# A change to a kernel

A Trainium2 kernel in raw Bass. Each change is traced through the code before it is run; then its result is given, and at the end why.

## The inputs

From the reference program:

~~~python
D_MODEL = 1024
BATCH = 1
SEQ = 256
DEPTH = 1
D_RNN = 1024
RNN_BLOCKS = 8
RNN_BW = D_RNN // RNN_BLOCKS
CONV_W = 4
LRU_C = 8.0
N_HEADS = 8
HEAD_DIM = 128
D_ATTN = N_HEADS * HEAD_DIM
MOBA_BLOCK = 256
MOBA_TOPK = 3
Q_CHUNK = 32
N_BRANCH = 2
D_FF = 2816
FFN_CONV_W = 3
D_IN = 2 * D_RNN + 3 * D_ATTN + N_BRANCH * D_MODEL
EPS = 1e-6
NEG = -1e30
ROPE_THETA = 10000.0
BLOCK = 128
HEAD_DIM_2 = 64
SWA_HEADS = 8
SWA_KV_HEADS = 2
SWA_GROUP = SWA_HEADS // SWA_KV_HEADS
WINDOW = 128
MLA_HEADS = 8
MLA_NOPE_DIM = 64
MLA_ROPE_DIM = 32
MLA_V_DIM = 64
MLA_QK_DIM = MLA_NOPE_DIM + MLA_ROPE_DIM
Q_LORA_RANK = 384
KV_LORA_RANK = 256
D_FF_2 = -(-8 * D_MODEL // (3 * 256)) * 256
IN_SIZES = [
    SWA_HEADS * HEAD_DIM_2,
    SWA_KV_HEADS * HEAD_DIM_2,
    SWA_KV_HEADS * HEAD_DIM_2,
    Q_LORA_RANK,
    KV_LORA_RANK,
    MLA_ROPE_DIM,
    D_MODEL,
    D_MODEL,
]
IN_WIDTH = int(sum(IN_SIZES))
IN_OFFSETS = [int(v) for v in np.cumsum(IN_SIZES)[:-1]]
def setup_inputs(seed=0):
    out = dict(first_inputs(seed))
    for name, value in second_inputs(seed + 1).items():
        if name != "x":
            out[name + "_2"] = value
    return out
def setup_inputs(seed=0):
    import zlib
    import numpy as np
    out = dict(_drawn_inputs(seed))
    spreads = {}
    factors = {'norm1_g': 6.286,
     'conv_b': 3.466,
     'b_r': 8.0,
     'b_i': 8.0,
     'q_norm_g': 8.0,
     'k_norm_g': 8.0,
     'norm2_g': 3.353,
     'ffn_conv_b': 8.0,
     'mix_norm_g_2': 8.0,
     'swa_sinks_2': 165.083,
     'q_norm_g_2': 8.0,
     'kv_norm_g_2': 8.0,
     'ffn_norm_g_2': 13.455,
     'final_norm_g_2': 23.969}
    for name, (base, spread) in spreads.items():
        noise = np.random.default_rng([zlib.crc32(name.encode()), seed]).standard_normal(out[name].shape)
        drawn = base * np.exp(spread * noise) if base else spread * noise
        out[name] = __import__('jax').numpy.asarray(drawn.astype(out[name].dtype))
    for name, factor in factors.items():
        out[name] = (out[name] * factor).astype(out[name].dtype)
    return out
~~~

## The kernel

This version passes the check below. Parts that the changes do not touch are left out, as marked.

~~~python
import numpy as np
import concourse.bass as bass
from concourse import mybir
from contextlib import ExitStack
P = 128
SEQ = 256
HALVES = SEQ // P
D = 1024
KD = D // P
FF = 2816
FT = FF // P
HEADS = 8
SLAB = 2048
WIDE = SLAB // KD
RING = 3
# ... lines 16 to 19 left out
FKW = 3
D_IN2 = 3488
SEQ_COLS = 1440
QLAT, KVLAT = 384, 256
OFF_KA, OFF_VA, OFF_QL, OFF_KVL, OFF_KR = 512, 640, 768, 1152, 1408
MLA_D, NOPE, ROPE, VD = 96, 64, 32, 64
# ... lines 26 to 30 left out
def slab_plan():
    plan = [("w_in", "strip", (0, i)) for i in range(2)]
    plan += [("w_in", "cols", WIDE * i) for i in range(2, 8)]
    plan += [("w_ri", "blocks", 0)]
    plan += [("w_in", "strip", (2 * WIDE * (4 + i // 2), i % 2)) for i in range(12)]
    plan += [("w_in", "strip", (2 * WIDE * (10 + i // 2), i % 2)) for i in range(8)]
    plan += [(w, "strip", (2 * WIDE * (i // 2), i % 2)) for w in ("w_proj_rnn", "w_proj_attn") for i in range(4)]
    plan += [("w_out", "cols", WIDE * i) for i in range(4)]
    ffn1 = len(plan)
# ... lines 40 to 46 stand in the diff
    plan += [("w_out_2", "cols", WIDE * i) for i in range(4)]
    ffn2 = len(plan)
    plan += [("ffn2", "loop", i) for i in range(3 * (FF // WIDE))]
    return plan, ffn1, ffn2
PLAN, FFN1, FFN2 = slab_plan()
# ... lines 52 to 55 left out
S2_SEQ, S2_GA, S2_UQ, S2_UKV, S2_GB = FFN1 + 33, FFN1 + 39, FFN1 + 43, FFN1 + 45, FFN1 + 46
# ... lines 57 to 59 left out
HEAD, CHUNK = 192, SEQ + 2 * WIDE
# ... lines 61 to 78 left out
def gate_strip(s):
    if S_GATE <= s < S_PR:
        return (s - S_GATE) // 2
    if S2_GA <= s < S2_UQ:
        return (s - S2_GA) // 2
    if S2_GB <= s < S2_OSWA:
        return 2 + (s - S2_GB) // 2
    return None
# ... lines 87 to 93 stand in the diff
        if kind == "loop":
            if s in (FFN1, FFN2):
                groups += [(s, i, "dve") for i in range(2 * STEPS)]
        elif kind == "blocks":
# ... lines 98 to 111 left out
GROUPS = group_plan()
GROUP_OF = {(s, i): g for g, (s, i, _) in enumerate(GROUPS)}
def bank_plan():
    banks, last, before = [], {}, []
# ... lines 116 to 127 left out
        elif s in (S2_OSWA + 1, S2_OMLA + 1):
# ... lines 129 to 137 left out
BANK, BEFORE = bank_plan()
def emptied(g):
    who = GROUPS[g][2]
    return who, sum(1 for x in GROUPS[:g + 1] if x[2] == who)
# ... lines 142 to 149 stand in the diff
PAIR_PV = {3: 0, 4: 1, 6: 2, 8: 3, 10: 4, 11: 5, 12: 6, 13: 7}
def pairs_at(s):
    return tuple(table.get(s - S2_GA) for table in (PAIR_TURN, PAIR_TURN_LATE, PAIR_S, PAIR_PT, PAIR_PV))
def early_att(s):
    return S_GATE < s < S_PA or S2_GA < s < S2_OUT
# ... lines 155 to 158 left out
def pair(p):
    return HEADS + p + 1
def program(nc, t):
    f32, f32r = mybir.dt.float32, mybir.dt.float32r
    ALU, ACT, AX = mybir.AluOpType, mybir.ActivationFunctionType, mybir.AxisListType.X
    with ExitStack() as ctx:
        def sb(name, shape, dt=f32):
            return ctx.enter_context(nc.sbuf_tensor(name, shape, dt))
        def sem(name):
            return ctx.enter_context(nc.semaphore(name))
# ... lines 169 to 178 left out
        XA = sb("xa", [P, SLAB])
        GG = sb("gg", [P, SLAB])
        VV = sb("vv", [P, SLAB])
        QK = sb("qk", [P, 2 * SLAB])
        qkT = sb("qkT", [P, 2, 2, SEQ])
# ... lines 184 to 189 left out
        ident = sb("ident", [P, P])
# ... lines 191 to 197 left out
        ropeB = sb("ropeB", [P, 2, HALVES, 16])
        krr = sb("krr", [P, HALVES, ROPE])
# ... lines 200 to 225 left out
        xa = XA[:, :].rearrange("p (k n) -> p k n", k=KD)
        gg = GG[:, :].rearrange("p (k n) -> p k n", k=KD)
        q_s = QK[:, 0:SLAB].rearrange("p (h d) -> p h d", h=HALVES)
        k_s = QK[:, SLAB:2 * SLAB].rearrange("p (h d) -> p h d", h=HALVES)
        v_s = VV[:, :].rearrange("p (h d) -> p h d", h=HALVES)
# ... lines 231 to 248 stand in the diff
        actf = QK[:, 2048:2560].rearrange("p (m n) -> p m n", m=2)
        act_parts = [tuple(a[:, 2 * i:2 * i + 2, :] for a in pairs[1]) for i in range(2)]
        fing = XA[:, 0:D]
        outp = GG[:, :].rearrange("p (h d) -> p h d", h=HALVES)
        pp = [ctx.enter_context(nc.psum_tensor(f"pp{i}", [P, 2, 512], f32)) for i in range(4)]
        ps = [pp[i // 2][:, i % 2, :] for i in range(8)]
# ... lines 255 to 257 left out
        PST, PSS, PSPT, PSPV, PSA, PSB = ps[2], (ps[3], ps[7]), (ps[4], ps[6]), ps[5], ps[6], ps[7]
# ... lines 259 to 264 left out
        def bank_halves(g):
            return ps[BANK[g]][:, :].rearrange("p (m n) -> p m n", m=2)
        def merged_bank(i):
# ... lines 268 to 274 stand in the diff
        PSCQ = (ps[3], ps[4], ps[3])
        soft = (sm, pr)
        def sums_bank(n):
            return PSA if n == 0 else ps[3]
        first_in = [sem(f"first_in{i}") for i in range(len(FIRST_PIECES) + 2)]
        in_misc, in_fing, out_done = sem("in_misc"), sem("in_fing"), sem("out_done")
        raw_in = [sem(f"raw_in{i}") for i in range(RING)]
        hi_ready, lo_ready, down_used = sem("hi_ready"), sem("lo_ready"), sem("down_used")
        group_done = sem("group_done")
        bank_free = {"act": sem("bank_free_act"), "dve": sem("bank_free_dve")}
        act_step, dve_step, pool_step = sem("act_step"), sem("dve_step"), sem("pool_step")
        dve_loop = [sem("dve_loop0"), sem("dve_loop1")]
        sp_exp, consts, tap0 = sem("sp_exp"), sem("consts"), sem("conv_tap0")
        pool_small, first_used, dve_hi = sem("pool_small"), sem("first_used"), sem("dve_hi")
        sp_in, sp_ready = sem("sp_in"), sem("sp_ready")
        x_ready, first_hi, first_lo, row_T = sem("x_ready"), sem("first_hi"), sem("first_lo"), sem("rstd_row_T")
        h_hi, h_lo, sq_ready, ssum, rms_root, rstd_ready, rms_root2, rstd2_ready = (sem(n) for n in (
            "h_hi", "h_lo", "sq_ready", "ssum", "rms_root", "rstd_ready", "rms_root2", "rstd2_ready"))
        sq_fold = sem("sq_fold")
        xa_ready, xa_hi, xa_lo = sem("xa_ready"), sem("xa_hi"), sem("xa_lo")
        g_ready = sem("g_ready")
        t_ready, sqt_ready, ya_ready, ya_hi, ya_lo = (
            sem(n) for n in ("t_ready", "sqt_ready", "ya_ready", "ya_hi", "ya_lo"))
        head_sq, head_sums = sem("head_squares"), sem("head_sums")
        qk_ss, qk_scaled, v_ready = sem("qk_ss"), sem("qk_scaled"), sem("v_ready")
        aT, aTe, aS, aM, aE, aN, aPT, aPTe, aPV, aH, aL = (sem(n) for n in (
            "att_T", "att_T_out", "att_S", "att_max", "att_exp", "att_norm", "att_PT", "att_PT_out",
            "att_PV", "yb_hi", "yb_lo"))
        merged, m_hi, m_lo = sem("merged"), sem("m_hi"), sem("m_lo")
# ... lines 304 to 310 stand in the diff
        rows_out, rows_T = sem("rows_out"), sem("rows_T")
        down_bank, fin_sq, fin_part, fin_root, fin_r, y_gained, y_scaled, y_ready = (sem(n) for n in (
            "down_bank", "fin_sq", "fin_part", "fin_root", "fin_r", "y_gained", "y_scaled", "y_ready"))
# ... lines 314 to 317 left out
        def used_value(s):
# ... lines 319 to 321 left out
            if base <= s < base + 3 * STEPS:
# ... lines 323 to 326 left out
                j, kind = divmod(i - 2, 3)
# ... lines 328 to 342 left out
        def _(sp_eng):
# ... lines 344 to 349 left out
            def load_at(s, slot):
                e.wait_ge(lo_ready, s - RING + 1)
                e.dma_start(raw[slot][:, :], t["slabs"][bass.ds(s, 1)].rearrange("o p n -> p (o n)")).then_inc(
# ... lines 353 to 362 left out
            for i, (c0, c1) in enumerate(FIRST_PIECES):
                cols = slice(HEAD + CHUNK * c0 if c0 else 0, HEAD + CHUNK * c1)
                e.dma_start(FIRST[:, cols], t["first"][:, cols]).then_inc(first_in[i], 16)
            for i in range(2):
                cols = slice(1024 * i, 1024 * i + 1024)
                e.dma_start(raw[2][:, cols], t["slabs"][2][:, cols]).then_inc(first_in[len(FIRST_PIECES) + i], 16)
            for s in range(RING, 2 * RING):
                load(s)
            e.dma_start(ident[:, :], t["ident"]).then_inc(in_misc, 16)
            e.dma_start(masks[:, :, :], t["masks"]).then_inc(in_misc, 16)
            for c in range(2):
                e.dma_start(ropeA[:, c], t["rope_a"][c].rearrange("(h p) d -> p h d", p=P)).then_inc(in_misc, 16)
                e.dma_start(ropeB[:, c], t["rope_b"][c].rearrange("(h p) d -> p h d", p=P)).then_inc(in_misc, 16)
# ... lines 376 to 381 left out
            def gains():
                e.wait_ge(m_lo, 8)
                e.dma_start(fing, t["final_norm_g"].rearrange("(a n) -> a n", a=1).to_broadcast([P, D])).then_inc(
# ... lines 385 to 392 left out
        def _(e):
# ... lines 394 to 398 left out
            def hi(slot, raw_v, used):
                e.wait_ge(raw_in[slot], raw_v)
                if used:
                    e.wait_ge(*used)
                e.activation(whi[slot][:, :], raw[slot][:, :], ACT.Copy).then_inc(hi_ready, 1)
# ... lines 404 to 406 left out
            def free_bank(ins):
                ins.then_inc(bank_free["act"], 1)
            def norm_hi(n, gains, h_dst, chunks):
                for c in chunks:
                    e.wait_ge(*x_value(n, c))
                    e.activation(h_dst[:, c, :], X[:, c, :], ACT.Copy, scale=gains[:, c:c + 1]).then_inc(h_hi, 1)
# ... lines 413 to 420 left out
            def att(step):
                u = unit_of(step)
                if u is not None:
                    b = u % 2
                    e.wait_ge(aT, u + 1)
# ... lines 426 to 428 left out
                    e.activation(kT[:, b, :], PST[:, SEQ:2 * SEQ], ACT.Copy, scale=qkg[:, :]).then_inc(aTe, 1)
                u = unit_of(step - LAG_PT)
                if u is not None:
# ... lines 432 to 434 left out
                    e.activation(pT[:, u % 2, :], PSPT[u % 2][:, 0:3 * P], ACT.Copy).then_inc(aPTe, 1)
                u = unit_of(step - LAG_PV)
                if u is not None:
                    e.wait_ge(aPV, u + 1)
                    e.activation(pairs[2][0][:, u, :], PSPV[:, 0:SEQ], ACT.Copy).then_inc(aH, 1)
                u = unit_of(step - LAG_E)
                if u is not None:
# ... lines 442 to 444 left out
                    for h, cols in ((0, slice(0, P)), (1, slice(P, 3 * P))):
                        ins = e.activation(pr[:, u % 3, cols], sm[:, u % 2, cols], ACT.Exp,
                                           bias=nb[:, u % 3, h:h + 1], scale=cq[:, 0, h, u:u + 1],
                                           accum_out=sums[:, u % 3, h:h + 1])
                    ins.then_inc(aE, 1)
# ... lines 450 to 461 stand in the diff
                e.activation(pT[:, :, :].rearrange("p u n -> p (u n)"), PSPT2[:, 0:6 * P], ACT.Copy).then_inc(aPTe, 1)
            def pair_hi(p):
                e.wait_ge(aPV, pair(p))
                e.activation(pairs[2][0][:, p, :], PSPV2, ACT.Copy).then_inc(aH, 1)
            def pair_exp(p):
                e.wait_ge(aM, pair(p))
# ... lines 468 to 478 left out
            def hi_part(dst, src, done):
                e.activation(dst, src, ACT.Copy).then_inc(hi_ready if done else first_hi, 1)
# ... lines 481 to 487 left out
            for i in range(2):
                squares(0, 2 + i)
                cols = slice(1024 * i, 1024 * i + 1024)
# ... lines 491 to 497 left out
            def xa_parts(s):
                e.wait_ge(xa_ready, s + 1)
                e.activation(pairs[1][0][:, 2 * s:2 * s + 2, :], xa[:, 2 * s:2 * s + 2, :], ACT.Copy).then_inc(xa_hi, 1)
            for s in range(S_XR, S_G):
                e.wait_ge(bank_free["dve"], s + 1)
# ... lines 503 to 515 left out
            for s in range(S_G, S_RI):
# ... lines 517 to 519 left out
                e.wait_ge(bank_free["dve"], s + 1)
                e.activation(gg[:, 2 * i:2 * i + 2, :], gg[:, 2 * i:2 * i + 2, :], ACT.Gelu_apprx_tanh).then_inc(g_ready, 1)
            for i in range(8):
                g = GROUP_OF[(S_RI, i)]
                e.wait_ge(group_done, g + 1)
                for m in range(2):
                    blk = 2 * (i % 4) + m
                    dst = (T0 if i < 4 else T1)[:, blk, :]
# ... lines 528 to 540 left out
            def evac_strip(s, dst, col):
                g = GROUP_OF[(s, 0)]
                width = strip_width(s)
# ... lines 544 to 560 left out
            for s in range(S_Q, S_GATE):
                pre(s + 3)
                which, i = divmod(s - S_Q, 4)
                dst = (q_s, k_s, v_s)[which]
# ... lines 565 to 610 left out
            def ffn(which, base, n0, func):
                g_up = GROUP_OF[(base, 0)]
                free0 = emptied(g_up)[1]
                def cross(j, i, dst, banks):
                    e.wait_ge(group_done, j * 2 + (g_up + i + 1))
                    e.activation(dst, banks[:, :, SEQ:2 * SEQ], ACT.Copy).then_inc(f_cross, 1)
                def post(j, pre_a, pre_b, pre_c, last=False):
# ... lines 618 to 633 left out
                    e.activation(act_parts[last][0], actf, ACT.Copy).then_inc(f_hi, 1)
# ... lines 635 to 647 left out
            def rows(c, h):
                e.wait_ge(down_bank, 2 * c + h + 1)
                e.activation(outp[:, h, 512 * c:512 * c + 512], ps[2 + 2 * h + c][:, :], ACT.Copy).then_inc(rows_out, 1)
# ... lines 651 to 669 left out
            e.wait_ge(bank_free["act"], U2_FREE[5])
# ... lines 671 to 675 left out
            e.activation(r2[:, 0, :], ss2[:, 0, :], ACT.Sqrt, bias=epst[:, :], scale=1.0 / QLAT)
            e.activation(r2[:, 1, :], ss2[:, 1, :], ACT.Sqrt, bias=epst[:, :], scale=1.0 / KVLAT).then_inc(cq_ss, 1)
            def cq_parts(r):
                e.wait_ge(cq_T, r + 1)
# ... lines 680 to 700 stand in the diff
                    pre(s + 2)
                if s == S2_UKV:
                    pair_exp(PAIR_S[S2_UQ + 1 - S2_GA])
# ... lines 704 to 758 left out
            e.activation(outp[:, 1, 0:512], outp[:, 1, 0:512], ACT.Copy, scale=finr[:, 1:2]).then_inc(y_scaled, 1)
# ... lines 760 to 762 left out
        def _(e):
# ... lines 764 to 868 left out
            for i in range(2):
                cols = slice(1024 * i, 1024 * i + 1024)
# ... lines 871 to 942 left out
            for s in range(S_Q, S_GATE):
# ... lines 944 to 955 left out
                if s == S_V + 1:
# ... lines 957 to 963 left out
                    for h in range(HALVES):
                        kk = k_s[:, h, :].rearrange("p (n d) -> p n d", n=HEADS)
# ... lines 966 to 970 left out
            def branch(s, h, quarters=False):
# ... lines 972 to 977 left out
                dst = gate_half(strip, h)
# ... lines 979 to 985 left out
                for q in range(2):
                    last = e.scalar_tensor_tensor(dst[:, q, :], dst[:, q, :], 1.0, bank_halves(g)[:, q, :], ALU.add,
# ... lines 988 to 1040 left out
            def ffn(which, base, n0, n):
# ... lines 1042 to 1055 left out
                def post(j, pre_a, pre_b, pre_c, last=False):
                    state[0] = 0
                    dst = upn[:, :, FKW - 1:] if which == 1 else cv
# ... lines 1059 to 1114 left out
            def rope_queries(a):
                if a == 0:
                    e.wait_ge(in_misc, 16 * 7)
                    e.wait_ge(bank_free["act"], U2_FREE[1])
                src = u2[:, :, 256 * a:256 * a + 256].rearrange("p h (n d) -> p h n d", n=4)
                dst = q_r[:, :, :].rearrange("p h (n b d) -> p h b n d", b=2, d=64)[:, :, a]
# ... lines 1121 to 1130 left out
                e.tensor_tensor(dst[:, :, :, 32:64], t2, t3, ALU.add).then_inc(rope_q, 1)
# ... lines 1132 to 1150 left out
                                           pcol[:, QLG + c:QLG + c + 1],
                                           pairs[1][0][:, c, :].bitcast(f32), ALU.mult,
                                           ALU.subtract).then_inc(cq_lo, 1)
# ... lines 1154 to 1165 stand in the diff
                    pair_norm(normal)
                if s == S2_UKV:
                    kv_evac(0)
# ... lines 1169 to 1219 left out
            def out_bank(h, c):
                cols = slice(512 * c, 512 * c + 512)
                e.scalar_tensor_tensor(outp[:, h, cols], ps[2 + 2 * h + c][:, :], finr[:, h:h + 1],
                                       fing[:, cols], ALU.mult, ALU.mult).then_inc(y_ready, 1)
# ... lines 1224 to 1227 left out
            e.tensor_tensor(outp[:, 1, 0:512], ps[4][:, :], fing[:, 0:512], ALU.mult).then_inc(y_gained, 1)
# ... lines 1229 to 1231 left out
        def _(e):
# ... lines 1233 to 1240 left out
            e.wait_ge(group_done, GROUP_OF[(S_RI, 7)] + 1)
# ... lines 1242 to 1253 left out
            def rotate(src1, src2, dst1, dst2, cos, sin, n, w, done=None):
                def t3(i):
                    return rope_p[:, i, 0:n * w].rearrange("p (n w) -> p n w", n=n)
                c = cos.unsqueeze(1).to_broadcast([P, n, w])
                s_ = sin.unsqueeze(1).to_broadcast([P, n, w])
                e.tensor_tensor(t3(0), src1, c, ALU.mult)
                e.tensor_tensor(t3(1), src2, s_, ALU.mult)
                e.tensor_tensor(t3(2), src2, c, ALU.mult)
                link(e.tensor_tensor(t3(3), src1, s_, ALU.mult))
                link(e.tensor_tensor(dst1, t3(0), t3(1), ALU.subtract))
                ins = e.tensor_tensor(dst2, t3(2), t3(3), ALU.add)
                if done:
                    ins.then_inc(done, 1)
                    e.wait_ge(done, 1)
                else:
                    link(ins)
            e.wait_ge(in_misc, 16 * 7)
            e.wait_ge(bank_free["act"], U2_FREE[3])
            for h in range(HALVES):
                src = u2[:, h, OFF_KA:OFF_KA + P].rearrange("p (n d) -> p n d", n=2)
                dst = k_r[:, h, :].rearrange("p (n d) -> p n d", n=2)
                rotate(src[:, :, 0:32], src[:, :, 32:64], dst[:, :, 0:32], dst[:, :, 32:64],
                       ropeA[:, 0, h, :], ropeA[:, 1, h, :], 2, 32, rope_ka if h else None)
            e.wait_ge(bank_free["act"], U2_FREE[5])
            for h in range(HALVES):
# ... lines 1279 to 1294 stand in the diff
                e.matmul(out, lhs[0], rhs[0], start=first, stop=False, skip_group_check=True)
                if between:
                    between()
                e.matmul(out, lhs[0], rhs[1], start=False, stop=False, skip_group_check=True)
                return e.matmul(out, lhs[1], rhs[0], start=False, stop=last, skip_group_check=True)
            def bank_ready(g):
                s, i = GROUPS[g][:2]
# ... lines 1302 to 1308 stand in the diff
            def weights(slot, k, cols, width):
                return tuple(w[slot][:, width * k:width * (k + 1)][:, cols] for w in (whi, wlo))
            def always(k):
                pass
            def feature_tiles(out, slot, kk, width, act, tiles, k0=0, ready=always):
                for k in range(kk):
                    ready(k)
                    for n, (c, o) in enumerate(tiles):
                        ins = three(out[:, o:o + SEQ], weights(slot, k, slice(c, c + P), width),
                                    (act[0][:, k0 + k, :], act[1][:, k0 + k, :]), n == 0 and k == 0, k == kk - 1)
                return ins
            def feature_pairs(out, slot, ready, act=ACT2):
                for k in range(KD):
                    ready(k)
                    w = [weights(slot, k, slice(P * m, P * m + P), WIDE) for m in range(2)]
                    for m in range(2):
                        e.matmul(out[:, m, :], w[m][0], act[:, k, :], start=k == 0, stop=False, skip_group_check=True)
                    for m in range(2):
# ... lines 1327 to 1339 stand in the diff
                width = strip_width(s)
                if half == 0 and strip >= 2:
                    e.wait_ge(bank_free["act"], emptied(GROUP_OF[(s - 3, 0)])[1])
# ... lines 1343 to 1361 left out
            def att(step):
                u = unit_of(step)
                if u is not None:
                    if u >= 1:
                        e.wait_ge(aTe, u)
# ... lines 1367 to 1373 left out
                    ins.then_inc(aT, 1)
                u = unit_of(step - LAG_S)
                if u is not None:
                    e.wait_ge(aTe, u + 1)
# ... lines 1378 to 1380 left out
                    if u == 1:
                        e.wait_ge(bank_free["act"], emptied(GROUP_OF[(S_GATE - 3, 0)])[1])
# ... lines 1383 to 1403 left out
            def pair_turn(p):
                e.wait_ge(aTe, pair(p) - 1)
                if p == 0:
# ... lines 1407 to 1437 stand in the diff
                e.wait_ge(aL, pair(p) - 1)
                if p == 0:
# ... lines 1440 to 1445 left out
            def pair_values(p):
                e.wait_ge(aPTe, pair(p))
                for h, mine, keys in ((0, slice(0, SEQ), slice(0, SEQ)), (1, slice(P, SEQ), slice(SEQ, 3 * P))):
                    for i in range(2):
# ... lines 1450 to 1454 left out
                        ins = e.matmul(PSPV2[64 * i:64 * i + 64, mine], v, pT[:, i, keys], start=h == 0, stop=h == 1,
                                       skip_group_check=True)
                ins.then_inc(aPV, 1)
            def pairs_first(s):
# ... lines 1459 to 1464 stand in the diff
                _, turn, scores, probs, _ = pairs_at(s)
                if turn is not None:
                    pair_turn(turn)
                if scores is not None:
                    pair_scores(scores)
                if probs is not None:
# ... lines 1471 to 1509 left out
            def slab(s, act, layout="feature", ready=always, hook=None):
                if s > 2:
                    e.wait_ge(lo_ready, s + 1)
                slot = s % RING
                kind = PLAN[s][1]
# ... lines 1515 to 1521 left out
                for i in range(n):
# ... lines 1523 to 1525 left out
                    def at(k, i=i):
# ... lines 1527 to 1543 left out
                    elif out_slab(s) is not None:
                        ins = feature_pairs(out_pair(s), slot, at, ACT0)
                    elif layout == "feature" and kind == "cols":
                        ins = feature_tiles(out, slot, KD, WIDE, act, [(0, 0), (P, SEQ)], ready=at)
# ... lines 1548 to 1559 stand in the diff
                    slot, last = k // 4, k == KD - 1
                    tiles = [(ps[m // 2][:, SEQ * (m % 2):SEQ * (m % 2) + SEQ],
                              weights(slot, k % 4, slice(P * m, P * m + P), 512)) for m in range(4)]
                    e.wait_ge(h_hi, k + 1)
                    e.wait_ge(*((hi_ready, slot + 1) if k % 4 == 3 else (first_hi, k - k // 4) if k else (dve_hi, 1)))
# ... lines 1565 to 1570 left out
                    e.wait_ge(*((lo_ready, slot + 1) if k % 4 == 3 else (first_lo, k - k // 4 + 1)))
# ... lines 1572 to 1581 left out
            for s in range(S_XR + 2, FFN1):
# ... lines 1583 to 1590 left out
                if s == S_V:
                    e.wait_ge(in_misc, 16 * 7)
                    e.wait_ge(rstd_ready, 1)
                    e.wait_ge(bank_free["act"], emptied(GROUP_OF[(S_RI, 7)])[1])
                    e.matmul(PST[:, 8:8 + HEADS], ones[0:1, :], rowt[:, :], start=True, stop=True).then_inc(sink_T, 1)
                ready = {
# ... lines 1597 to 1614 left out
            def ffn(which, base, n, n0):
# ... lines 1616 to 1654 left out
                def step(j, first=False):
                    s = j * 3 + (base - 1)
                    for i in range(2):
                        wide(j, s + i, (base + 2 + i) % RING, i,
                             lambda: e.wait_ge(bank_free["dve"], (j - 1) * 2 + (free0 + i)))
# ... lines 1660 to 1679 left out
            for s in range(S2_SEQ, FFN2):
                ready = {
                    S2_SEQ: lambda k: (rows_turn(1) if k == 2 else None, e.wait_ge(h_lo, 2 * KD + k + 1)),
                    S2_SEQ + 1: lambda k: e.wait_ge(h_lo, 2 * KD + k + 1),
                    S2_UQ: lambda k: e.wait_ge(cq_lo, k + 1),
                    S2_UKV: lambda k: e.wait_ge(cq_lo, 3 + k + 1),
                    S2_OSWA: lambda k: e.wait_ge(aL, pair(k)),
                    S2_OMLA: lambda k: e.wait_ge(aL, pair(4 + k)),
# ... lines 1688 to 1695 left out
def packed_slab(s, inputs):
    def rows(w, k):
        return w.reshape(k, P, -1).transpose(1, 0, 2)
    name, kind, arg = PLAN[s]
    if kind == "blocks":
        parts = [rows(np.asarray(inputs[w])[0], KD) for w in ("w_r", "w_i")]
        return np.concatenate(parts, axis=1).reshape(P, -1)
    if kind == "loop":
        up, gate, down = (n + ("" if name == "ffn1" else "_2") for n in ("w_up", "w_gate", "w_down"))
        if arg < 2:
            name, kind, arg = (up, gate)[arg], "cols", 0
        else:
# ... lines 1708 to 1711 left out
            name, kind, arg = (up, gate)[which], "cols", WIDE * (j + 1)
    w = np.asarray(inputs[name])[0]
    if kind == "swa":
        w = w[:, arg:arg + 512].reshape(2, 4, 64, 512).transpose(0, 2, 1, 3)
        return w.reshape(P, -1)
    if kind == "strip":
        col, half = arg
# ... lines 1719 to 1726 stand in the diff
        out[s, :, 0:slab_columns(s)] = packed_slab(s, inputs)
    return out
_INS = ['swa_sinks_2', 'final_norm_g_2']
# ... lines 1730 to 1738 left out
def constants():
# ... lines 1740 to 1742 left out
    before = np.where(k > q, 0.0, NEG)
    masks = np.stack([np.concatenate([causal, 0 * causal, causal], 1),
                      np.concatenate([causal, before, causal], 1)], 1).astype(np.float32)
    def rope(dim):
# ... lines 1747 to 1767 left out
~~~

## The check

Each version is built for the chip and then run in the instruction-level simulator with its race detector on. The run must end, and the outputs must be finite and agree with the reference within bounds. A version can fail by a data race, a semaphore race, a deadlock, NaN or inf, wrong values, a read of memory that it has not written, or a refusal by the build. The simulator fills memory that was never written with NaN and refuses most reads of bytes that still belong to an earlier tile.

## Change 1, to the kernel above

~~~diff
--- before.py
+++ after.py
@@ -40,7 +40,7 @@
     plan += [("ffn1", "loop", i) for i in range(3 * (FF // WIDE))]
     plan += [("w_in_2", "strip", (2 * WIDE * (i // 2), i % 2)) for i in range(6)]
     plan += [("w_in_2", "strip", (SEQ_COLS + 2 * WIDE * (i // 2), i % 2)) for i in range(4)]
-    plan += [("w_uq_2", "rows3", 0), ("w_uq_2", "rows3", QLAT), ("w_ukv_2", "rows2", 0)]
+    plan += [("w_uq_2", "nope", 0), ("w_uq_2", "rope", 0), ("w_ukv_2", "kv", 0)]
     plan += [("w_in_2", "strip", (SEQ_COLS + 2 * WIDE * (i // 2), i % 2)) for i in range(4, 8)]
     plan += [("w_o_swa_2", "swa", 512 * i) for i in range(2)]
     plan += [("w_o_mla_2", "rows4", 512 * i) for i in range(2)]
@@ -87,7 +87,7 @@
 def slab_columns(s):
     if PLAN[s][1] == "strip":
         return 4 * strip_width(s)
-    return 3 * QLAT if PLAN[s][1] == "rows3" else SLAB
+    return {"nope": 3 * HEADS * NOPE, "rope": 3 * HEADS * ROPE}.get(PLAN[s][1], SLAB)
 def group_plan():
     groups = []
     for s, (_, kind, _) in enumerate(PLAN):
@@ -142,8 +142,9 @@
 LAG_S, LAG_E, LAG_N, LAG_PT, LAG_PV = 1, 2, 3, 4, 5
 def steps_at(s):
     return [s - S_GATE] if S_GATE <= s < S_PR + LAG_PV else []
-PAIR_TURN = {1: 0, 2: 1, 3: 2, 8: 4, 9: 5, 10: 6, 11: 7}
+PAIR_TURN = {1: 0, 2: 1, 3: 2}
 PAIR_TURN_LATE = {4: 3}
+ROPE_K_TURN, ROPE_Q_TURN = 3, 8
 PAIR_S = {1: 0, 2: 1, 3: 2, 5: 3, 8: 4, 9: 5, 10: 6, 11: 7}
 PAIR_PT = {2: 0, 3: 1, 5: 2, 7: 3, 9: 4, 10: 5, 11: 6, 12: 7}
 PAIR_N = {2: 0, 3: 1, 4: 2, 9: 4, 10: 5, 11: 6, 12: 7}
@@ -231,18 +232,17 @@
         rnn_t = pr[:, :, :].rearrange("p a n -> p (a n)")[:, 0:4 * SEQ].rearrange("p (a n) -> p a n", a=4)
         rnn_sq = sm[:, :, :].rearrange("p a n -> p (a n)")[:, 0:2 * SEQ].rearrange("p (a n) -> p a n", a=2)
         rope_t, rope_p = T1[:, 0:4, :], T1[:, 4:8, :]
-        def kv_parts(bank, h, c):
-            src = bank[:, :].rearrange("p (n d) -> p n d", n=4)
-            return ((kf[:, h, 4 * c:4 * c + 4, 0:NOPE], src[:, :, 0:NOPE]),
-                    (vb[:, h, 4 * VD * c:4 * VD * c + 4 * VD].rearrange("p (n d) -> p n d", n=4), src[:, :, NOPE:P]))
+        def nope_parts(dst, bank, c):
+            src = bank[:, :].rearrange("p (m n) -> p m n", m=2)
+            return [(dst[0:NOPE, 4 * c + r:4 * c + r + 3:2, :], src[NOPE * r:NOPE * r + NOPE, :, :]) for r in range(2)]
         u2 = QK[:, 0:HALVES * SEQ_COLS].rearrange("p (h d) -> p h d", h=HALVES)
         vb = QK[:, HALVES * SEQ_COLS:HALVES * SEQ_COLS + HALVES * HEADS * VD].rearrange(
             "p (h d) -> p h d", h=HALVES)
         q_r = VV[:, 0:1024].rearrange("p (h d) -> p h d", h=HALVES)
         k_r = VV[:, 1024:1280].rearrange("p (h d) -> p h d", h=HALVES)
-        qb = XA[:, 0:HALVES * HEADS * MLA_D].rearrange("p (h n d) -> p h n d", h=HALVES, n=HEADS)
-        qbf = XA[:, 0:HALVES * HEADS * MLA_D].rearrange("p (h d) -> p h d", h=HALVES)
-        kf = GG[:, 0:HALVES * HEADS * MLA_D].rearrange("p (h n d) -> p h n d", h=HALVES, n=HEADS)
+        q_m = XA[:, :].rearrange("p (n t) -> p n t", n=HEADS)
+        k_m = GG[:, :].rearrange("p (n t) -> p n t", n=HEADS)
+        qrr = qkT[:, 1, :, :]
         upn = QK[:, 0:2 * (SEQ + FKW - 1)].rearrange("p (m n) -> p m n", m=2)
         cv = QK[:, 1024:1536].rearrange("p (m n) -> p m n", m=2)
         gt = QK[:, 1536:2048].rearrange("p (m n) -> p m n", m=2)
@@ -268,7 +268,8 @@
             return PSM[i % 4][:, :].rearrange("p (m n) -> p m n", m=2)
         def merged_tiles(i):
             return slice(2 * (i % 4), 2 * (i % 4) + 2)
-        PST2, PSS2 = pp[1], pp[3]
+        PSS2 = pp[3]
+        PSKR, PSQR = ps[2][0:ROPE, SEQ:2 * SEQ], ps[3]
         PSPT2 = pp[2][:, :, :].rearrange("p b n -> p (b n)")
         PSPV2 = ps[5][:, SEQ:2 * SEQ]
         PSX = (ps[0], ps[1], ps[2], ps[3])
@@ -304,7 +305,9 @@
         m_T = sem("merged_T")
         rope_q, rope_ka, cq_ss, cq_r, cq_s, cq_T, cq_hi, cq_lo = (sem(n) for n in (
             "rope_q", "rope_ka", "cq_ss", "cq_r", "cq_scaled", "cq_T", "cq_hi", "cq_lo"))
-        qb_ready, kv_ready, mla_ready, rope_k = sem("qb_ready"), sem("kv_ready"), sem("mla_ready"), sem("rope_k")
+        rope_k, rope_kT, rope_k0, rope_k_all = (sem(n) for n in ("rope_k", "rope_kT", "rope_k_head0", "rope_k_heads"))
+        rope_mq, rope_qT, rope_q_act, rope_q_dve = (sem(n) for n in (
+            "rope_mla_q", "rope_qT", "rope_q_out_act", "rope_q_out_dve"))
         sink_T, sink_ready = sem("sink_T"), sem("sink_ready")
         f_cross, f_conv, gate_scaled, f_glu, f_act, f_hi, f_lo = (sem(n) for n in (
             "f_cross", "f_conv", "gate_scaled", "f_glu", "f_act", "f_hi", "f_lo"))
@@ -450,12 +453,19 @@
             def pair_turned(p):
                 e.wait_ge(aT, pair(p))
                 e.wait_ge(aS, pair(p) - 1)
-                if p < 4:
+                if p == 0:
                     ins = e.activation(qkT[:, 0, :, :], PST[:, :].rearrange("p (i n) -> p i n", i=2), ACT.Copy)
                 else:
-                    ins = e.activation(qkT[0:MLA_D, :, :, :].rearrange("p u i n -> p u (i n)"), PST2[0:MLA_D, :, :],
-                                       ACT.Copy)
+                    ins = e.activation(qkT[:, 0, 0, :], PST[:, 0:SEQ], ACT.Copy)
                 ins.then_inc(aTe, 1)
+            def rope_key_out():
+                e.wait_ge(rope_kT, 1)
+                e.activation(k_m[NOPE:MLA_D, 0, :], PSKR, ACT.Copy).then_inc(rope_k0, 1)
+            def rope_query_out(r):
+                e.wait_ge(rope_qT, 1)
+                e.activation(q_m[NOPE:MLA_D, r:r + 5:4, :],
+                             PSQR[ROPE * r:ROPE * r + ROPE, :].rearrange("p (j n) -> p j n", j=2),
+                             ACT.Copy).then_inc(rope_q_act, 1)
             def pair_probs(p):
                 e.wait_ge(aPT, pair(p))
                 e.wait_ge(aPV, pair(p) - 1)
@@ -680,21 +690,33 @@
                 for c in CQ_ROUND[r]:
                     e.activation(pairs[1][0][:, c, :], PSCQ[r][:, SEQ * (c % 2):SEQ * (c % 2) + SEQ],
                                  ACT.Copy, scale=pcol[:, QLG + c:QLG + c + 1]).then_inc(cq_hi, 1)
-            def uq_evac(s, h):
-                g = GROUP_OF[(s, h)]
+            def uq_evac(s, i):
+                g = GROUP_OF[(s, i)]
                 e.wait_ge(group_done, g + 1)
-                i = s - S2_UQ
-                free_bank(e.activation(qbf[:, h, QLAT * i:QLAT * i + QLAT], ps[BANK[g]][:, 0:QLAT], ACT.Copy))
+                if s > S2_UQ:
+                    free_bank(e.activation(qrr[:, i, :], ps[BANK[g]][:, 0:HEADS * ROPE], ACT.Copy))
+                    return
+                for dst, src in nope_parts(q_m, ps[BANK[g]], i):
+                    ins = e.activation(dst, src, ACT.Copy)
+                free_bank(ins)
             def kv_evac(i):
                 g = GROUP_OF[(S2_UKV, i)]
                 e.wait_ge(group_done, g + 1)
-                for dst, src in kv_parts(ps[BANK[g]], i // 2, 1):
-                    ins = e.activation(dst, src, ACT.Copy)
+                if i < 2:
+                    for dst, src in nope_parts(k_m, ps[BANK[g]], i):
+                        ins = e.activation(dst, src, ACT.Copy)
+                else:
+                    ins = e.activation(vb[:, i - 2, :], ps[BANK[g]][:, :], ACT.Copy)
                 free_bank(ins)
             for s in range(S2_GA, FFN2):
                 turn, late_turn, scores, probs, values = pairs_at(s)
                 if turn is not None:
                     pair_turned(turn)
+                if s - S2_GA == ROPE_K_TURN:
+                    rope_key_out()
+                if s - S2_GA == ROPE_Q_TURN:
+                    rope_query_out(0)
+                    rope_query_out(2)
                 if values is not None:
                     pair_hi(values)
                 if early_att(s) and s not in (S2_UQ, S2_UKV):
@@ -1154,12 +1176,22 @@
             def kv_evac(i):
                 g = GROUP_OF[(S2_UKV, i)]
                 e.wait_ge(group_done, g + 1)
-                for dst, src in kv_parts(ps[BANK[g]], i // 2, 0):
-                    ins = e.tensor_copy(dst, src)
+                if i < 2:
+                    for dst, src in nope_parts(k_m, ps[BANK[g]], i):
+                        ins = e.tensor_copy(dst, src)
+                else:
+                    ins = e.tensor_copy(vb[:, i - 2, :], ps[BANK[g]][:, :])
                 ins.then_inc(bank_free["dve"], 1)
+            def rope_query_out(r):
+                e.wait_ge(rope_qT, 1)
+                e.tensor_copy(q_m[NOPE:MLA_D, r:r + 5:4, :],
+                              PSQR[ROPE * r:ROPE * r + ROPE, :].rearrange("p (j n) -> p j n", j=2)).then_inc(rope_q_dve, 1)
             for s in range(S2_GA, FFN2):
                 _, _, scores, _, values = pairs_at(s)
                 normal = PAIR_N.get(s - S2_GA)
+                if s - S2_GA == ROPE_Q_TURN:
+                    rope_query_out(1)
+                    rope_query_out(3)
                 if values is not None:
                     pair_lo(values)
                 if normal is not None:
@@ -1279,16 +1311,15 @@
                 src = u2[:, h, OFF_KR:OFF_KR + ROPE].unsqueeze(1)
                 dst = krr[:, h, :].unsqueeze(1)
                 rotate(src[:, :, 0:16], src[:, :, 16:32], dst[:, :, 0:16], dst[:, :, 16:32],
-                       ropeB[:, 0, h, :], ropeB[:, 1, h, :], 1, 16)
-                ins = e.tensor_copy(kf[:, h, :, NOPE:MLA_D],
-                                    krr[:, h, :].unsqueeze(1).to_broadcast([P, HEADS, ROPE]))
-            ins.then_inc(rope_k, 1)
-            for i in range(2):
-                for h in range(HALVES):
-                    e.wait_ge(bank_free["act"], emptied(GROUP_OF[(S2_UQ + i, h)])[1])
-                    src = qb[:, h, 4 * i:4 * i + 4]
-                    rotate(src[:, :, 64:80], src[:, :, 80:96], src[:, :, 64:80], src[:, :, 80:96],
-                           ropeB[:, 0, h, :], ropeB[:, 1, h, :], 4, 16, mla_ready if i and h else None)
+                       ropeB[:, 0, h, :], ropeB[:, 1, h, :], 1, 16, rope_k if h else None)
+            for h in range(HALVES):
+                e.wait_ge(bank_free["act"], emptied(GROUP_OF[(S2_UQ + 1, h)])[1])
+                src = qrr[:, h, :].rearrange("p (n d) -> p n d", n=HEADS)
+                rotate(src[:, :, 0:16], src[:, :, 16:32], src[:, :, 0:16], src[:, :, 16:32],
+                       ropeB[:, 0, h, :], ropeB[:, 1, h, :], HEADS, 16, rope_mq if h else None)
+            e.wait_ge(rope_k0, 1)
+            e.tensor_copy(k_m[NOPE:MLA_D, 1:HEADS, :],
+                          k_m[NOPE:MLA_D, 0:1, :].to_broadcast([ROPE, HEADS - 1, SEQ])).then_inc(rope_k_all, 1)
         @block.tensor
         def _(e):
             def three(out, lhs, rhs, first, last, between=None):
@@ -1302,7 +1333,10 @@
                 if s in (S2_GA, S2_GA + 1):
                     e.wait_ge(bank_free["dve"], emptied(GROUP_OF[(FFN1, 2 * STEPS - 1)])[1])
                 elif s == S2_OSWA + 1:
-                    e.wait_ge(aTe, pair(7))
+                    e.wait_ge(aTe, pair(3))
+                    e.wait_ge(rope_k0, 1)
+                    e.wait_ge(rope_q_act, 2)
+                    e.wait_ge(rope_q_dve, 2)
                 elif BEFORE[g] is not None:
                     who, n = emptied(BEFORE[g])
                     e.wait_ge(bank_free[who], n)
@@ -1327,13 +1361,13 @@
                         ins = e.matmul(out[:, m, 0:SEQ], w[m][1], act[:, k, 0:SEQ], start=False, stop=k == KD - 1,
                                        skip_group_check=True)
                 return ins
-            def positions(out, slot, kk, width, act, cols, halves_, k0=0, ready=always):
+            def positions(out, slot, kk, width, act, cols, halves_, k0=0, ready=always, w0=0):
                 for k in range(kk):
                     ready(k)
                     for n, (h, o) in enumerate(halves_):
                         ins = three(out[:, o:o + cols.stop - cols.start],
                                     tuple(a[:, k0 + k, P * h:P * h + P] for a in act),
-                                    weights(slot, k, cols, width), n == 0 and k == 0, k == kk - 1)
+                                    weights(slot, w0 + k, cols, width), n == 0 and k == 0, k == kk - 1)
                 return ins
             def strips(s, act, ready):
                 strip, half = strip_of(s), PLAN[s][2][1]
@@ -1407,31 +1441,47 @@
                     e.wait_ge(rope_q, 2)
                     e.wait_ge(rope_ka, 1)
                     e.wait_ge(bank_free["act"], emptied(GROUP_OF[(S2_GA - 1, 0)])[1])
+                for h in range(HALVES):
+                    ins = e.transpose(PST[:, P * h:P * h + P], q_r[:, h, P * p:P * p + P], ident[:, :])
+                if p == 0:
+                    for h in range(HALVES):
+                        ins = e.transpose(PST[:, SEQ + P * h:SEQ + P * h + P], k_r[:, h, :], ident[:, :])
+                ins.then_inc(aT, 1)
+            def rope_key_turn():
+                e.wait_ge(rope_k, 1)
+                e.wait_ge(aTe, pair(0))
+                for h in range(HALVES):
+                    ins = e.transpose(PSKR[:, P * h:P * h + P], krr[:, h, :], ident[:, :])
+                ins.then_inc(rope_kT, 1)
+            def rope_query_turn():
+                e.wait_ge(rope_mq, 1)
+                for h in range(HALVES):
+                    for j in range(2):
+                        ins = e.transpose(PSQR[:, SEQ * j + P * h:SEQ * j + P * h + P], qrr[:, h, P * j:P * j + P],
+                                          ident[:, :])
+                ins.then_inc(rope_qT, 1)
+            def pair_scores(p):
+                if p < 4:
+                    e.wait_ge(aTe, pair(p))
                 if p == 4:
-                    e.wait_ge(mla_ready, 1)
-                    e.wait_ge(rope_k, 1)
-                    for i in (2, 3):
+                    for i in range(4):
                         who, n = emptied(GROUP_OF[(S2_UKV, i)])
                         e.wait_ge(bank_free[who], n)
-                for n in range(1 if p < 4 else 2):
-                    for h in range(HALVES):
-                        for i in range(2):
-                            if p < 4:
-                                src = q_r[:, h, P * p:P * p + P] if i == 0 else k_r[:, h, :]
-                            else:
-                                src = (qb, kf)[i][:, h, 2 * (p - 4) + n, :]
-                            o = SEQ * i + P * h
-                            ins = e.transpose(PST2[0:P if p < 4 else MLA_D, n, o:o + P], src, ident[:, :])
-                ins.then_inc(aT, 1)
-            def pair_scores(p):
-                e.wait_ge(aTe, pair(p))
+                    e.wait_ge(rope_k_all, 1)
+                    e.wait_ge(rope_q_act, 1)
+                    e.wait_ge(rope_q_dve, 1)
+                if p == 5:
+                    e.wait_ge(rope_q_act, 2)
+                    e.wait_ge(rope_q_dve, 2)
                 e.wait_ge(aM, pair(p) - 1)
                 for cols, mine, keys in ((slice(0, P), slice(0, P), slice(0, P)),
                                          (slice(P, 3 * P), slice(P, SEQ), slice(0, SEQ))):
                     for i in range(2):
-                        rows, b = (slice(64 * i, 64 * i + 64), 0) if p < 4 else (slice(0, MLA_D), i)
-                        ins = e.matmul(PSS2[:, i, cols], qkT[rows, b, 0, mine], qkT[rows, b, 1, keys], start=True,
-                                       stop=True)
+                        if p < 4:
+                            q, k = (qkT[64 * i:64 * i + 64, 0, c, :] for c in range(2))
+                        else:
+                            q, k = (x[0:MLA_D, 2 * (p - 4) + i, :] for x in (q_m, k_m))
+                        ins = e.matmul(PSS2[:, i, cols], q[:, mine], k[:, keys], start=True, stop=True)
                 ins.then_inc(aS, 1)
             def pair_turn_probs(p):
                 e.wait_ge(aN, pair(p))
@@ -1459,6 +1509,10 @@
                 turn, _, _, _, values = pairs_at(s)
                 if turn is not None:
                     pair_turn(turn)
+                if s - S2_GA == ROPE_K_TURN:
+                    rope_key_turn()
+                if s - S2_GA == ROPE_Q_TURN:
+                    rope_query_turn()
                 if values is not None:
                     pair_values(values)
             def pairs_second(s):
@@ -1548,12 +1602,15 @@
                     elif S2_OSWA <= s < S2_OUT:
                         ins = positions(out, slot, 4, 512, act, slice(0, 512), [(i, 0)],
                                         k0=4 if s >= S2_OMLA else 0, ready=at)
-                    elif kind == "rows3":
-                        ins = positions(out, slot, 3, QLAT, act, slice(0, QLAT), [(i, 0)], ready=at)
+                    elif kind == "nope" or (kind == "kv" and i < 2):
+                        ins = feature_tiles(out, slot, 3 if kind == "nope" else 2, HEADS * NOPE, act,
+                                            [(2 * P * i, 0), (2 * P * i + P, SEQ)], k0=0 if kind == "nope" else 3,
+                                            ready=at)
+                    elif kind == "rope":
+                        ins = positions(out, slot, 3, HEADS * ROPE, act, slice(0, HEADS * ROPE), [(i, 0)], ready=at)
                     else:
-                        h, c = divmod(i, 2)
-                        ins = positions(out, slot, 2, 1024, act, slice(512 * c, 512 * c + 512), [(h, 0)], k0=3,
-                                        ready=at)
+                        ins = positions(out, slot, 2, HEADS * VD, act, slice(0, HEADS * VD), [(i - 2, 0)], k0=3,
+                                        ready=at, w0=2)
                     ins.then_inc(group_done, 1)
             def first_pair():
                 for k in range(KD):
@@ -1719,8 +1776,14 @@
         return rows(w[D // 2 * half:D // 2 * half + D // 2, col:col + strip_width(s)], KD // 2).reshape(P, -1)
     if kind == "cols":
         return rows(w[:, arg:arg + slab_columns(s) // KD], KD).reshape(P, -1)
-    k, width = {"rows4": (4, 512), "rows3": (3, QLAT), "rows2": (2, 1024)}[kind]
-    return rows(w[:, arg:arg + width], k).reshape(P, -1)
+    if kind in ("nope", "rope"):
+        heads = w.reshape(QLAT, HEADS, MLA_D)[:, :, slice(0, NOPE) if kind == "nope" else slice(NOPE, MLA_D)]
+        return rows(heads.reshape(QLAT, -1), 3).reshape(P, -1)
+    if kind == "kv":
+        heads = w.reshape(KVLAT, HEADS, NOPE + VD)
+        parts = [rows(heads[:, :, c].reshape(KVLAT, -1), 2).reshape(P, -1) for c in (slice(0, NOPE), slice(NOPE, NOPE + VD))]
+        return np.concatenate(parts, axis=1)
+    return rows(w[:, arg:arg + 512], 4).reshape(P, -1)
 def packed_slabs(inputs):
     out = np.zeros((SLABS, P, SLAB), np.float32)
     for s in range(2, SLABS):
~~~

### Trace

1. Hunks in order.
   - The plan turns the three projection slabs into "nope", "rope" and "kv"; `slab_columns` gives 1536 and 768.
   - `PAIR_TURN` loses 4..7, and `ROPE_K_TURN` = 3 and `ROPE_Q_TURN` = 8 arrive.
   - Views `q_m` (XA), `k_m` (GG), `qrr` (qkT[:, 1]) and `nope_parts` replace qb, kf and kv_parts.
   - PSUM: PST2 goes; PSKR is ps[2] rows 0:32, columns 256:512; PSQR is ps[3].
   - Semaphores rope_kT, rope_k0, rope_k_all, rope_mq, rope_qT, rope_q_act and rope_q_dve arrive.
   - ACT, DVE, Pool and PE get new evacuations, rotations, transposes and waits; packing follows.

2. Weight layout. "nope" packs three k chunks of 512 columns, 1536 in all. "rope" packs three of 256, 768 in all. "kv" packs 2*512 for K and then 2*512 for V; `w0=2` with width 512 reads V from column 1024. Each chunk matches `weights(slot, k, cols, width)`. `k0=3` selects the KV latents, as before. Whether an omitted line still names an old kind is not shown.

3. Head order. Group i of "nope" has tiles at weight columns 256i and 256i+128. Tile m holds heads 4i+2m and 4i+2m+1, on partitions 0:64 and 64:128. `dst[0:NOPE, 4*c+r:4*c+r+3:2]` gives heads 4c+r and 4c+r+2. For c=1, r=1 the slice 5:8:2 is 5 and 7, in bounds. The two tiles fill one bank; only n=0, k=0 has start, and the second tile's first matmul finds clear bits and overwrites. The values are right.

4. Query rope. `qrr` is [128, 2, 256], exactly 8*32. The rotation needs n*w = 128 columns of a 256-column temporary. Its four product reads are linked before `dst1` is written, so the in-place form holds. Transposing 128 columns puts head 4j+r on partitions 32r..32r+31, and `r:r+5:4` is r and r+4; r=3 gives 3 and 7. ACT handles r=0,2 and DVE r=1,3: different quadrants of ps[3], which the Trainium skill's PSUM page says may be accessed at once.

5. Does PSQR overwrite data still being read in ps[3]? PSCQ uses ps[3]. Before `rope_query_turn` at offset 8, the PE passed S2_UKV at offset 6 with `e.wait_ge(cq_lo, 3 + k + 1)`, up to 5. All low parts were therefore finished, and the low part subtracts the high part, so both reads are over.

6. Removed waits. `mla_ready` and `rope_k` at pair 4 are replaced in `pair_scores(4)` by all four UKV bank_free waits, rope_k_all >= 1, rope_q_act >= 1 and rope_q_dve >= 1. Pair 4 reads heads 0 and 1, written by r=0 and r=1. Pair 5 waits for 2 and 2 and reads heads 2 and 3. Pairs 6 and 7 use heads 4..7 from the same four copies. V writes are covered by UKV groups 2 and 3, split DVE/ACT by even/odd i.

7. Could this hang? PE's rope_query_turn waits for rope_mq, Pool's after both UQ+1 evacuations at offset 5. ACT and DVE read it at offset 8 before the later pair work, and PE issues the turn in `pairs_first`. Pool's last copy needs only rope_k0 from offset 3. `bank_ready(S2_OSWA+1)`, at offset 12, needs aTe = pair(3), reached by the late turn at offset 4. No cycle appears in the printed lines. Any unseen wait for a higher aTe cannot be judged.

8. Now ps[2] at offset 3. PE executes `pair_turn(2)`: it waits aTe >= pair(2)-1 = 10, transposes into `PST[:, 0:256]`, and increments aT to 11. Immediately after comes `rope_key_turn`:
   `e.wait_ge(rope_k, 1)`, `e.wait_ge(aTe, pair(0))`, then transposes into PSKR.
   With pair(0) = 9, aTe is already 10. rope_k comes from Pool's independent rotation and can be satisfied long before.

9. ACT at the same offset runs `pair_turned(2)`: after aT >= 11 and aS >= 10 it reads `PST[:, 0:SEQ]`, partitions 0..127 of ps[2]. Its completion makes aTe 11. What puts that read before or after PSKR's writes? aT is raised by the transpose before them, and the PE wait asks only for 9. ACT's rope_kT wait comes after this read. Nothing orders the pair. The bytes differ, columns 0:256 against 256:512, but both touch ps[2], quadrant 0.

10. The Trainium skill's PSUM page says a PE write and an ACT read on one bank and quadrant collide even at disjoint columns, so guarding must go by bank. Before the change, pair 0 wrote both halves before one aT increment, and every later turn waited for the previous aTe, so ps[2] was guarded. `pair_turn_probs` likewise waits on aL for the previous pair before writing the bank shared by PSPT2 and PSPV2, whose columns are disjoint.

11. Does another wait close it? An aTe value of pair(2) would, but the printed value is pair(0). No slab or bank wait can stand between the calls: `pairs_first` calls `pair_turn` and then `rope_key_turn`, and the latter is printed whole. The mirror case, `pair_turn(3)` against `rope_key_out`, waits only aTe >= 11, which is raised before rope_key_out reads; gate-bank waits between may order it, but those lines are partly left out.

12. Remaining places. q_m and k_m fill exactly 2048 columns each; fing is loaded only after m_lo reaches 8. `k_m[64:96]` copies start on a quadrant. The 32-row key transpose writes PSKR rows 0:32, and ACT copies them to 64:96 with rope_k0. K stays in qkT[:, 0, 1] for pairs 1..3, since only the query half is rewritten. Packed values, shapes and initial writes hold.

13. Weighing. Arithmetic, shapes and data hand-offs look sound. The fault met first is the unordered bank access of step 9: PE transposes into PSKR while ACT may read pair 2 from ps[2]. The bytes are disjoint, so a byte-only race check would let it pass; a bank-level check should report it. The forecast is a data race in the form of a PSUM bank conflict, with real doubt about the detector's granularity.

Verdict before the run: it fails with a data race (chance of passing: 42 in 100).

### Result

The version failed with a data race.

~~~text
PsumBankConflict: PSUM bank conflict (core 0): Activation READ(pp1) and the earlier PE WRITE(pp1) both use PSUM bank 2, partitions 0-31, and nothing orders them: the earlier instruction is PE instruction #2590 and engine Activation is only synchronized with PE instructions through #2588.
Prior Instruction I-4700 :  PE Matmult out=[dt.float32@pp1_set+384:[[1024, 32], [1, 128]]] in=[dt.float32@ident_set:[[128, 128], [1, 128]], dt.float32@krr_set+32:[[64, 128], [1, 32]]] start_tensor_calc=True stop_tensor_calc=True is_transpose=True tile_size=(128, 32) tile_position=(0, 0)  update:S[rope_kT]++1
Current Instruction I-905 : ACT Activation wait:S[att_S]>=10 out=[dt.float32@qkT_set:[[1024, 128], [1, 256]]] in=[dt.float32@pp1_set:[[1024, 128], [1, 256]], 0, 1, 0] func=ActivationFunctionType.Copy  update:S[att_T_out]++1
~~~

## Trying a fix

Step 9 found it. PE #2590 is the second transpose of `rope_key_turn`, writing pp1+384. Activation I-905, waiting for att_S >= 10, is `pair_turned(2)`, known after PE only through #2588. The wait must be `pair(2)`, 11. Step 11's mirror may need mending too: `pair_turn(3)` is made to await `rope_k0`.

~~~diff
--- before.py
+++ after.py
@@ -1442,4 +1442,6 @@
                     e.wait_ge(rope_ka, 1)
                     e.wait_ge(bank_free["act"], emptied(GROUP_OF[(S2_GA - 1, 0)])[1])
+                if p == 3:
+                    e.wait_ge(rope_k0, 1)
                 for h in range(HALVES):
                     ins = e.transpose(PST[:, P * h:P * h + P], q_r[:, h, P * p:P * p + P], ident[:, :])
@@ -1450,5 +1452,5 @@
             def rope_key_turn():
                 e.wait_ge(rope_k, 1)
-                e.wait_ge(aTe, pair(0))
+                e.wait_ge(aTe, pair(2))
                 for h in range(HALVES):
                     ins = e.transpose(PSKR[:, P * h:P * h + P], krr[:, h, :], ident[:, :])
~~~

With aTe at 11, ACT has read pair 2 before PE writes the key half; with `rope_k0`, ACT has read the key half before pair 3 is written. ACT needs only aT 11 and aS 10, raised by earlier PE work, so no cycle appears in the printed lines. The main doubt is a second fault behind the first, such as another bank conflict on ps[3] or a left-out wait on a higher aTe. Chance of passing: 75 in 100.

The patched version passed the check.

The pass confirms the order by bank: with `pair(2)`, the key transposes follow ACT's copy of pair 2. It does not show that the `rope_k0` wait was needed, since no run had the `pair(2)` hunk without it; the patched version was not run on a chip. For `rope_k0` ACT needs `rope_kT` as well as aT 11 and aS 10; the PE raises it before `pair_turn(3)`, so that wait closes no cycle in the printed lines either. The patch cures the fault and keeps the new layout. It gives up the overlap of those transposes with that copy and, unless a left-out wait already ruled it out, of pair 3's turn with `rope_key_out`.

## Why change 1 failed

The deciding rule is in the Trainium skill's PSUM page: order between engines goes by bank and quadrant, not by bytes. By that page, a chip that overlaps the two accesses raises `PSUM_COLLISION`, and the read mostly returns wrong data.

The old kernel wrote both halves of a turn before its one aT increment, and each later turn waited for the previous aTe.

The trace in hindsight. The forecast was right, and steps 8 to 10 decided it.

Step 7 overstates one thing: Pool's last copy "needs only rope_k0 from offset 3". Its queue first passes the rotations' waits, including both UQ+1 evacuations at offset 5. No cycle follows from that.

The doubt in step 13 about the detector's granularity is settled: it reports a conflict for disjoint columns.

The second suspicion, step 11's `pair_turn(3)` against `rope_key_out`, rested partly on left-out waits. The message does not name it. The patched version guards it, but no run shows whether a left-out wait already did. Steps 2 and 7 left open what the unprinted lines hold: old kind names and higher aTe waits.

To carry over. When a change adds an access to a PSUM bank, check that every access by another engine to the same bank and quadrant is ordered before or after it, by its own wait or through a chain of others, even where the columns differ. Here that covers the last reader of the other half and, for the next writer, the new half's reader. As long as the semaphore is not reset or decremented in between, a value of it that the same engine has already waited for orders nothing new.
